# A change to a kernel

A Trainium2 kernel in raw Bass. Each change is traced through the code before it is run; then its result is given, and at the end why.

## The inputs

From the reference program:

~~~python
D_MODEL = 1024
BATCH = 1
SEQ = 512
DEPTH = 1
D_PLE = 256
HEAD_DIM = 64
ROPE_DIM = HEAD_DIM // 4
ROPE_THETA = 500000.0
N_HEADS_A = 8
N_HEADS_B = 8
WIDTH_A = N_HEADS_A * HEAD_DIM
WIDTH_B = N_HEADS_B * HEAD_DIM
N_IDX_HEADS = 8
IDX_DIM = 64
TOPK_MAX = 256
Q_BLOCK = 128
EPS = 1e-6
NEG = -1e30
SPLITS = (WIDTH_A, HEAD_DIM, HEAD_DIM, WIDTH_A,
          N_IDX_HEADS * IDX_DIM, IDX_DIM, N_IDX_HEADS,
          WIDTH_B, WIDTH_B, WIDTH_B, N_HEADS_B, WIDTH_B)
D_IN = sum(SPLITS)
ROPE_THETA_2 = 10000.0
BLOCK = 128
SWA_HEADS = 8
SWA_KV_HEADS = 2
SWA_GROUP = SWA_HEADS // SWA_KV_HEADS
WINDOW = 128
MLA_HEADS = 8
MLA_NOPE_DIM = 64
MLA_ROPE_DIM = 32
MLA_V_DIM = 64
MLA_QK_DIM = MLA_NOPE_DIM + MLA_ROPE_DIM
Q_LORA_RANK = 384
KV_LORA_RANK = 256
D_FF = -(-8 * D_MODEL // (3 * 256)) * 256
IN_WIDTH = int(sum(IN_SIZES))
IN_OFFSETS = [int(v) for v in np.cumsum(IN_SIZES)[:-1]]
_drawn_inputs = setup_inputs
def setup_inputs(seed=0):
    out = dict(first_inputs(seed))
    for name, value in second_inputs(seed + 1).items():
        if name != "x":
            out[name + "_2"] = value
    return out
def setup_inputs(seed=0):
    import zlib
    import numpy as np
    out = dict(_drawn_inputs(seed))
    spreads = {}
    factors = {'g_post': 4.427,
     'g_ple': 4.707,
     'mix_norm_g_2': 8.0,
     'swa_sinks_2': 182.463,
     'q_norm_g_2': 8.0,
     'kv_norm_g_2': 8.0,
     'ffn_norm_g_2': 5.708,
     'final_norm_g_2': 23.931}
    for name, (base, spread) in spreads.items():
        noise = np.random.default_rng([zlib.crc32(name.encode()), seed]).standard_normal(out[name].shape)
        drawn = base * np.exp(spread * noise) if base else spread * noise
        out[name] = __import__('jax').numpy.asarray(drawn.astype(out[name].dtype))
    for name, factor in factors.items():
        out[name] = (out[name] * factor).astype(out[name].dtype)
    return out
~~~

## The kernel

This version passes the check below. Parts that the changes do not touch are left out, as marked.

~~~python
from contextlib import ExitStack
import numpy as np
import concourse.bass as bass
from concourse import mybir
F32 = mybir.dt.float32
F32R = mybir.dt.float32r
BF16 = mybir.dt.bfloat16
ALU = mybir.AluOpType
ACT = mybir.ActivationFunctionType
P = 128
S = 512
NB = S // P
D = 1024
KD = D // P
DH = 64
H = 8
# ... lines 17 to 22 left out
QR, KVR, MR = 384, 256, 32
MQK = DH + MR
# ... lines 25 to 45 left out
def constants():
# ... lines 47 to 61 left out
    for n, half, freqs in (
# ... lines 63 to 65 left out
    ):
        ang = (pos * freqs.astype(f)[None, None, :]).astype(f)
        put("cos" + n, np.cos(ang).reshape(P, NB * half))
        put("sin" + n, np.sin(ang).reshape(P, NB * half))
# ... lines 70 to 83 stand in the diff
            k += size
        units[name] = (first, len(sizes), rows // P, n)
    w1, w2 = "w_in", "w_in_2"
    unit("qi", D, 4, [(w1, O_QI, WA)])
    unit("sm", D, 8, [(w1, O_KI, 72), (w1, O_FB, 8), (w1, O_KA, 128)])
    unit("qb", D, 4, [(w1, O_QB, WA)])
    unit("kb", D, 4, [(w1, O_KB, WA)])
# ... lines 91 to 97 left out
        for n, arr in (("ya", "w_branch_a"), ("yb", "w_branch_b")):
# ... lines 99 to 103 left out
        unit(f"pg{i}", D, 4, [("w_ple_gate", 512 * i, 512)])
    unit("sq", D, 4, [(w2, O2_Q, 512)])
    unit("skv", D, 8, [(w2, O2_KV, 256)])
    unit("ql", D, 4, [(w2, O2_QL, QR)])
# ... lines 108 to 117 stand in the diff
        for n, arr in (("za", "w_o_swa_2"), ("zb", "w_o_mla_2")):
            unit(f"{n}{i}", WA, 4, [(arr, 512 * i, 512)])
    for i in range(2):
        unit(f"wp{i}", D, 4, [("w_out_2", 512 * i, 512)])
# ... lines 122 to 124 left out
    return chunks, units
CHUNKS, UNITS = plan_weights()
# ... lines 127 to 140 left out
ATT = {n: Attn(n, i, k) for i, (n, k) in enumerate((("fox", causal_keys), ("dsa", causal_keys),
                                                    ("swa", band_keys), ("mla", causal_keys)))}
NU = NB * H
SIDE = {"fox": ("ga", "qa"), "dsa": ("m0", "m1"), "swa": ("n0", "n1"), "mla": ("n2", "n3")}
def side_steps(unit, groups):
    first, n, _, _ = UNITS[unit]
    return [(c, j, k) for tiles in groups for c in range(first, first + n) for j in tiles
# ... lines 148 to 158 stand in the diff
    return done + sum(per * max(0, i - start + 1) for start, per in SIDE_TAIL[name])
def side_end(name, tile):
    step = 12 + 4 * (tile % 2) + 16 * (tile // 2)
    return next(i for i in range(NU + 9) if side_count(name, i) >= step)
PAIR_HI_AT, PAIR_LO_AT = {6: 2, 14: 3}, {6: 2, 14: 3}
ROUNDS_KA, ROUNDS_PAIR, ROUNDS_VB, ROUNDS_NEXT = 2, 7, 1, 1
PT_W = NB * (NB + 1)
RING = 5
LAG_R, LAG_T, LAG_HI, LAG_LO, LAG_PV = 2, 4, 4, 5, 8
def plan_banks():
    count = [0] * 8
    use = {}
    def fill(stage, banks):
        use[stage] = []
        for b in banks:
            use[stage].append((b, count[b]))
            count[b] += 1
    four = [0, 1, 2, 3]
# ... lines 177 to 197 left out
    attention("dsa")
    for i, n in enumerate(("m2", "m3", "ya0", "yb0", "ya1", "yb1", "wo0", "wo1")):
        fill(n, ([0, 3, 6, 7], [1, 2, 4, 5])[i % 2])
    fill("e", four + four)
    fill("norm2", [6, 7]); fill("pg0", four); fill("pg1", four)
    fill("norm3", [6, 7])
    fill("sq", four); fill("norm4", [6, 7]); fill("skv", four)
    fill("ql", four); fill("kvl", four)
# ... lines 206 to 215 stand in the diff
    fill("f0", four); fill("norm5", [6, 7])
    for i in range(1, DFF // 256):
        fill(f"f{i}", four)
    fill("xr", list(range(8))); fill("down", list(range(8)))
    return use
USE = plan_banks()
def build(nc, dram, out):
    ctx = ExitStack()
    with ctx:
        def sb(name, shape, dt=F32):
            return ctx.enter_context(nc.sbuf_tensor(name, shape, dt))
        def sem(name):
            return ctx.enter_context(nc.semaphore(name))
        def place(name, offset, shape, dt=F32):
            with ExitStack() as st:
                if offset:
                    st.enter_context(nc.sbuf_tensor("below_" + name, [P, int(offset * 256)], F32))
                return st.enter_context(nc.sbuf_tensor(name, shape, dt))
# ... lines 234 to 295 left out
        pT2 = place("pT2", 0, [P, 2, PT_W, P], F32R)
        tm2 = place("tm2", 16, [P, NB, S])
        sp2 = place("sp2", 24, [P, NB, H, P], F32R)
        sqS = place("sqS", 40, [P, H, S], F32R)
        skv = place("skv", 56, [P, NB, 256])
        kd2 = place("kd2", 60, [P, 2, 2, NB, P], F32R)
        skS = place("skS", 68, [P, 2, 2, S], F32R)
# ... lines 303 to 315 stand in the diff
        oB = place("oB", 20, [P, NB, S])
        sgN0, sgN1, sgN3 = place("sgN0", 115, [P, NB, S]), place("sgN1", 123, [P, NB, S]), place("sgN3", 28, [P, NB, S])
        sgN2 = place("sgN2", 110.5, [P, S])
        gates2 = ([sgN0[:, j, :] for j in range(NB)] + [sgN1[:, j, :] for j in range(NB)]
# ... lines 320 to 336 left out
        filled = [sem(f"filled{i}") for i in range(8)]
        emptied = [sem(f"emptied{i}") for i in range(8)]
        w_landed = [sem(f"w_landed{i}") for i in range(2)]
        w_hi_ready, w_lo_ready, w_used = sem("w_hi_ready"), sem("w_lo_ready"), sem("w_used")
        x_landed = [sem(f"x_landed{i}") for i in range(len(X_PIECES))]
        qi_landed = [sem(f"qi_landed{i}") for i in range(len(W_PIECES))]
        qi_hi, qi_lo = sem("qi_hi"), sem("qi_lo")
        gains_landed, cst_landed, small_landed, p_landed = sem("gains_landed"), sem("cst_landed"), sem("small_landed"), sem("p_landed")
        ones_ready, half_ready = sem("ones_ready"), sem("half_ready")
# ... lines 346 to 352 stand in the diff
        relued = sem("relued")
        qb_scaled = sem("qb_scaled")
        biased, exped = sem("biased"), sem("exped")
        u_mul, u_hi_ready, u_lo_ready = sem("u_mul"), sem("u_hi_ready"), sem("u_lo_ready")
        gate_ready = sem("gate_ready")
        split_hi, split_lo, v_lo_ready = sem("split_hi"), sem("split_lo"), sem("v_lo_ready")
        row_inv, scaled, sinked, p_hi = sem("row_inv"), sem("scaled"), sem("sinked"), sem("p_hi")
        pair_hi_ready, pair_lo_ready = sem("pair_hi_ready"), sem("pair_lo_ready")
        head_landed = [sem(f"head_landed{i}") for i in range(2)]
        mla_hi_ready, mla_lo_ready = sem("mla_hi_ready"), sem("mla_lo_ready")
        x_back, x_stored = sem("x_back"), sem("x_stored")
        sg_ready, z_ready = sem("sg_ready"), sem("z_ready")
        p_hi_ready, p_lo_ready = sem("p_hi_ready"), sem("p_lo_ready")
# ... lines 366 to 372 stand in the diff
        first_half_hi = sem("first_half_hi")
        rows_moved = sem("rows_moved")
        x_dram = nc.dram_tensor("x_scratch", (P, KD * S), F32, kind="Internal").ap()
        cum_dram = nc.dram_tensor("cum_scratch", (H, S), F32, kind="Internal").ap()
        def pair_hi(part, j):
            return ((tQ, tK), (oddQ, oddK))[j % 2][part][:, :].bitcast(F32R)
        def pair_lo(part, j):
            return (qbT, kbT)[part][:, j, :].bitcast(F32R)
# ... lines 381 to 383 left out
        def wait_filled(eng, stage, i):
            b, n = USE[stage][i]
            eng.wait_ge(filled[b], n + 1)
        def wait_emptied(eng, stage, i):
            b, n = USE[stage][i]
            eng.wait_ge(emptied[b], n + 1)
        def bank_of(stage, i):
            return bank[USE[stage][i][0]]
        def empties(ins, stage, i):
            ins.then_inc(emptied[USE[stage][i][0]], 1)
        def wait_used(eng, c):
            if c in LAST_OF:
                wait_filled(eng, LAST_OF[c], len(USE[LAST_OF[c]]) - 1)
            else:
                eng.wait_ge(w_used, sum(1 for i in range(c + 1) if i not in LAST_OF))
# ... lines 399 to 423 left out
            steps_ready, chunks_ready = ((qi_hi, w_hi_ready), (qi_lo, w_lo_ready))[part_]
            ins.then_inc(chunks_ready if k % 4 == 3 else steps_ready, 1)
        def w_view(buf, c):
# ... lines 427 to 434 stand in the diff
        def _(sp_):
            sp_.dma_start(gv[:], dram["gains"]).then_inc(gains_landed, 16)
            xv = dram["xT"].rearrange("(k p) t -> p k t", p=P)
            def load(c):
                if c >= 2:
                    sp_.wait_ge(w_hi_ready, c - 1)
# ... lines 441 to 447 stand in the diff
                sp_.dma_start(cB[:, h % 2, :], cum_dram[h:h + 1, :].broadcast_to([P, S])).then_inc(cum_landed[h % 2], 16)
            def stack_head(h):
                sp_.wait_ge(pair_hi_ready, 2 * (h // 2) + 2)
                sp_.wait_ge(pair_lo_ready, 2 * (h // 2) + 2)
                r = slice(DH * (h % 2), DH * (h % 2) + DH)
                hi, lo = ([f(p, h // 2)[r, :] for p in range(2)] for f in (pair_hi, pair_lo))
                for dst, top, bottom in ((fQ[:, h % 2, :], hi[0], lo[0]), (fK[:, h % 2, 0, :], hi[1], hi[1]),
# ... lines 455 to 461 stand in the diff
                a, b = W_PIECES[i]
                src = dram[arr][0, a * P:b * P, c0:c0 + w].rearrange("(k p) n -> p k n", p=P)
                dst = w_raw[:, a // 4, 512 * (a % 4):512 * (a % 4) + 512 * (b - a)]
                sp_.dma_start(dst.rearrange("p (k n) -> p k n", n=w), src).then_inc(qi_landed[i], 16)
            sp_.dma_start(bfg[:], dram["b_forget"].broadcast_to([P, H])).then_inc(small_landed, 16)
            sp_.dma_start(snk[:, 0, :], dram["swa_sinks_2"].broadcast_to([P, H])).then_inc(small_landed, 16)
            for c in range(2, len(CHUNKS)):
                load(c)
                if c == UNITS["sm"][0]:
                    sp_.dma_start(ident[:], dram["cst"][:, 0:P]).then_inc(cst_landed, 16)
                    sp_.dma_start(cst[:], dram["cst"][:, P:]).then_inc(cst_landed, 16)
                if c == UNITS["vb"][0]:
                    wait_emptied(sp_, "cum", 0)
                    sp_.dma_start(cum_dram, cT[:, :]).then_inc(cum_stored, 16)
                    sp_.wait_ge(cum_stored, 16)
# ... lines 477 to 481 left out
                if c == UNITS["qa"][0]:
                    for h in range(2, H):
                        wait_emptied(sp_, "fox.l", NB * (h - 1) - 1)
                        load_cum(h)
                        stack_head(h)
                if c == UNITS["wo0"][0] + 1:
                    sp_.wait_ge(u_lo_ready, 16)
                    sp_.dma_start(xT[:], xv).then_inc(x_back, 16)
                if c == UNITS["ya0"][0]:
                    sp_.wait_ge(u_lo_ready, 8)
                    sp_.dma_start(pr[:], dram["pT"].rearrange("(k p) t -> p k t", p=P)).then_inc(p_landed, 16)
                if c == UNITS["skv"][0]:
                    sp_.wait_ge(x_new, 16)
                    sp_.dma_start(x_dram, xT[:].rearrange("p k t -> p (k t)")).then_inc(x_stored, 16)
                if c == UNITS["za0"][0]:
                    wait_emptied(sp_, "mla.o", H - 1)
                    sp_.dma_start(xT[:].rearrange("p k t -> p (k t)"), x_dram).then_inc(x_back, 16)
                if c == UNITS["down"][0] + 4:
                    sp_.wait_ge(ff_lo, NF)
                    sp_.dma_start(gfin[:], dram["final_norm_g_2"].broadcast_to([P, D])).then_inc(small_landed, 16)
            for b in range(NB):
                sp_.wait_ge(fin_ready, b + 1)
                sp_.dma_start(out[0, b * P:(b + 1) * P, :], xr[:, b, :]).then_inc(stored, 16)
            sp_.wait_ge(stored, 16 * NB)
        @block.gpsimd
        def _(pool):
# ... lines 508 to 510 left out
            def lo_through(c_end):
                for c in range(next_chunk[0], min(c_end + 1, len(CHUNKS))):
                    n = CHUNKS[c][0] * CHUNKS[c][1]
                    if c == UNITS["pg0"][0] + 1:
                        pool.wait_ge(x_new, 5)
                    if c in BY_DVE:
                        pool.wait_ge(w_lo_ready, c + 1)
                        next_chunk[0] = c + 1
                        continue
                    pool.wait_ge(w_hi_ready, c + 1)
                    pool.tensor_tensor(out=w_lo[:, c % 2, 0:n], in0=w_raw[:, c % 2, 0:n],
                                       in1=w_hi[:, c % 2, 0:n].bitcast(F32), op=ALU.subtract).then_inc(w_lo_ready, 1)
                    next_chunk[0] = c + 1
# ... lines 524 to 529 left out
            def lo_quarter(c, q):
# ... lines 531 to 534 left out
                ins = pool.tensor_tensor(out=w_lo[:, c % 2, at], in0=w_raw[:, c % 2, at],
# ... lines 536 to 539 left out
            def scale_rows(name, sc_):
                a = ATT[name]
                for i in range(NU):
# ... lines 543 to 552 left out
                    if name == "mla" and b >= NB - 2 and h + 2 < H:
                        pool.wait_ge(scaled, a.index * NU + i + 1)
                        split_head(h + 2, (b - NB + 2,))
            def split_pair(j):
                for p, t in enumerate((qbT, kbT)):
                    pool.wait_ge(pair_hi_ready, 2 * j + p + 1)
                    pool.tensor_tensor(out=pair_lo(p, j), in0=t[:, j, :], in1=pair_hi(p, j).bitcast(F32),
# ... lines 560 to 569 stand in the diff
            split_pair(0)
            lo_through(UNITS["ga"][0])
            split_pair(1)
            lo_through(UNITS["ga"][0] + 1)
            scale_rows("fox", sp)
            lo_through(UNITS["m0"][0] + 1)
# ... lines 576 to 584 stand in the diff
        def _(act):
            nxt = [2]
            def hi_through(c_end):
                for c in range(nxt[0], min(c_end + 1, len(CHUNKS))):
                    n = CHUNKS[c][0] * CHUNKS[c][1]
                    act.wait_ge(w_landed[c % 2], landed[c])
                    if c >= 2:
                        wait_used(act, c - 2)
                    act.activation(w_hi[:, c % 2, 0:n], w_raw[:, c % 2, 0:n], ACT.Copy).then_inc(w_hi_ready, 1)
                    nxt[0] = c + 1
            def ahead(unit):
                first, n, _, _ = UNITS[unit]
                hi_through(first + n)
            def evac(stage, i, dst, src=None, scale=1.0):
                wait_filled(act, stage, i)
                src = bank_of(stage, i)[:] if src is None else src
                empties(act.activation(dst, src, ACT.Copy, scale=scale), stage, i)
            def square(n, j, src):
# ... lines 603 to 605 left out
                act.activation(sq[:, j % 2, :], src, ACT.Square).then_inc(sq_ready, 1)
# ... lines 607 to 610 left out
            def hi_half(c, q):
                n = CHUNKS[c][0] * CHUNKS[c][1] // 2
                at = slice(q * n, q * n + n)
                if q == 0:
                    act.wait_ge(w_landed[c % 2], landed[c])
# ... lines 616 to 630 left out
            def exps(name, sc_, pt, rows):
                a = ATT[name]
                scale = MQK ** -0.5 if name == "mla" else DH ** -0.5
                for i in range(NU + LAG_PV + 1):
                    if i > LAG_PV and (i - LAG_PV) % NB == 0:
# ... lines 636 to 639 left out
                        act.activation(rows[:, :], bank_of(name + ".o", h)[DH:P, :], ACT.Copy).then_inc(rows_moved, 1)
                    if LAG_HI <= i < NU + LAG_HI:
# ... lines 642 to 645 left out
                        act.activation(p_views(a, u, pt, 0), t_view(a, u), ACT.Copy).then_inc(p_hi, 1)
# ... lines 647 to 665 left out
            def split_high(tm_, st, n_roped):
                act.wait_ge(roped, n_roped)
                for b in range(NB):
                    act.activation(st[:, b, :, 0:DH], tm_[:, b, :].rearrange("p (h d) -> p h d", h=H),
                                   ACT.Copy).then_inc(split_hi, 1)
# ... lines 671 to 728 left out
            exps("fox", sp, pT, low_rows)
# ... lines 730 to 738 left out
            exps("dsa", sp, pT, low_rows)
# ... lines 740 to 754 left out
            def sums_high(base, y, z_hi, next_y, next_w):
                for t in range(KD):
# ... lines 757 to 761 left out
                    act.activation(z_hi[t], y[:, t, :], ACT.Copy).then_inc(u_hi_ready, 1)
            sums_high(0, yA, z_hi1, "yb1", "wo0")
            for j in range(2):
                act.wait_ge(p_landed, 16)
                act.activation(pH[:, j, :], pr[:, j, :], ACT.Copy).then_inc(p_hi_ready, 1)
# ... lines 767 to 778 left out
            for j in range(KD):
                act.wait_ge(x_new, j + 1)
                act.activation(aH[:, j, :], xT[:, j, :], ACT.Copy).then_inc(a_hi_ready, 1)
# ... lines 782 to 806 left out
            for j in range(KD):
                act.wait_ge(x_new, 8 + j + 1)
                act.activation(aH[:, j, :], xT[:, j, :], ACT.Copy, scale=gv[:, GV["mix"] + j:GV["mix"] + j + 1]).then_inc(a_hi_ready, 1)
# ... lines 810 to 821 left out
            act.wait_ge(roped, 4 + 2 * NB)
# ... lines 823 to 840 left out
            for stage, tiles, dst, g, base in (("t.cq", 3, cqH, "q", 0), ("t.ck", 2, ckH, "kv", 3)):
                for j in range(tiles):
                    wait_filled(act, stage, j)
                    act.activation(dst[:, j, :], bank_of(stage, j)[:], ACT.Copy,
# ... lines 845 to 866 stand in the diff
                act.wait_ge(*att_done("swa" if i < 4 else "mla"))
                act.activation(uH2[:, i, :], o[:, i % 4, :], ACT.Copy).then_inc(u_hi_ready, 1)
                if i == 3:
                    ahead("za0")
            for q in range(8, 16):
                gate_sigmoid(2, q)
            ahead("zb0")
            sums_high(8, yA2, z_hi, "zb1", "wp0")
            for j in range(KD):
# ... lines 876 to 878 left out
                act.activation(aH[:, j, :], xT[:, j, :], ACT.Copy, scale=gv[:, GV["ffn"] + j:GV["ffn"] + j + 1]).then_inc(a_hi_ready, 1)
# ... lines 880 to 882 left out
            for f in range(DFF // 256):
# ... lines 884 to 887 left out
                for j in range(2):
                    t = 2 * f + j
                    act.wait_ge(ff_prod, t + 1)
                    act.activation(fH[:, t, :], fg[:, j, :], ACT.Copy).then_inc(ff_hi, 1)
# ... lines 892 to 903 left out
        def _(dve):
# ... lines 905 to 909 left out
            def once_low(dst, hi, src):
                splits[0] += 1
                dve.wait_ge(split_hi, splits[0])
                dve.tensor_tensor(out=dst, in0=src, in1=hi.bitcast(F32), op=ALU.subtract).then_inc(split_lo, 1)
# ... lines 914 to 937 left out
            def rope(x, shape, half, cos, sin, t0, t1):
# ... lines 939 to 944 left out
                dve.tensor_tensor(out=x2, in0=x2, in1=t1, op=ALU.add).then_inc(roped, 1)
                ropes[0] += 1
                dve.wait_ge(roped, ropes[0])
            def rope_blocks(x, heads, half, which, rp):
                cos, sin = (rope_tab(n + which, half).rearrange("p b (o f) -> p b o f", o=1)
                            .broadcast_to([P, NB, heads, half]) for n in ("cos", "sin"))
                n = NB * heads * half
                t0, t1 = (rp[:, i, 0:n].rearrange("p (b h f) -> p b h f", b=NB, h=heads) for i in range(2))
                rope(x, None, half, cos, sin, t0, t1)
# ... lines 954 to 959 left out
            def evac(stage, i, dst, src=None):
                wait_filled(dve, stage, i)
                empties(dve.tensor_copy(dst, bank_of(stage, i)[:] if src is None else src), stage, i)
# ... lines 963 to 1010 left out
                            gate_tile(SIDE[name][0], j, {"fox": gA[:, j, :], "dsa": gates1[j], "swa": gates2[j],
                                                         "mla": gates2[2 * NB + j]}[name])
            def gate_tile(unit, j, dst):
                wait_filled(dve, unit, j)
                empties(mult(dst, bank_of(unit, j)[:], rB[:]), unit, j)
            def split_pair(j):
                if j >= 2:
                    for h in range(2):
                        dve.wait_ge(head_landed[h], 96 * (j - 1))
                for p, t in enumerate((qbT, kbT)):
                    dve.tensor_copy(pair_hi(p, j), t[:, j, :]).then_inc(pair_hi_ready, 1)
# ... lines 1022 to 1029 stand in the diff
                at = slice(q * n, q * n + n)
                if q == 0:
                    dve.wait_ge(w_lo_ready, c)
                    dve.wait_ge(first_half_hi, BY_DVE.index(c) + 1)
                else:
                    dve.wait_ge(w_hi_ready, c + 1)
                ins = dve.tensor_tensor(out=w_lo[:, c % 2, at], in0=w_raw[:, c % 2, at],
                                        in1=w_hi[:, c % 2, at].bitcast(F32), op=ALU.subtract)
                if q == 1:
                    ins.then_inc(w_lo_ready, 1)
            def split_low(tm_, st):
                for b in range(NB):
                    splits[0] += 1
                    dve.wait_ge(split_hi, splits[0])
                    dve.tensor_tensor(out=st[:, b, :, DH:P], in0=tm_[:, b, :].rearrange("p (h d) -> p h d", h=H),
                                      in1=st[:, b, :, 0:DH].bitcast(F32), op=ALU.subtract).then_inc(split_lo, 1)
            def twice_low(dst, hi, src):
                splits[0] += 2
                dve.wait_ge(split_hi, splits[0])
                for c in range(2):
                    dve.tensor_tensor(out=dst[:, :, c * DH:(c + 1) * DH], in0=src,
                                      in1=hi[:, :, c * DH:(c + 1) * DH].bitcast(F32), op=ALU.subtract).then_inc(split_lo, 1)
            def blend(base, names, y, part, z_hi, z_lo, gates):
                def low(t):
                    dve.wait_ge(u_hi_ready, 2 * base + 8 + t + 1)
                    dve.tensor_tensor(out=z_lo[t], in0=y[:, t, :], in1=z_hi[t].bitcast(F32),
                                      op=ALU.subtract).then_inc(u_lo_ready, 1)
# ... lines 1057 to 1075 left out
            for j in range(KD + 1):
                if j < KD:
                    dve.wait_ge(a_hi_ready, j + 1)
                    dve.scalar_tensor_tensor(out=aL[:, j, :], in0=xT[:, j, :], scalar=gv[:, GV["pre"] + j:GV["pre"] + j + 1],
                                             in1=aH[:, j, :].bitcast(F32), op0=ALU.mult, op1=ALU.subtract).then_inc(a_lo_ready, 1)
# ... lines 1081 to 1179 left out
            for i in range(9):
# ... lines 1181 to 1188 left out
                if i >= 1:
                    dve.wait_ge(u_hi_ready, i)
                    dve.tensor_tensor(out=uL[:, i - 1, :], in0=tmp[:, (i - 1) % 2, :],
                                      in1=uH[:, i - 1, :].bitcast(F32), op=ALU.subtract).then_inc(u_lo_ready, 1)
# ... lines 1193 to 1195 left out
            for j in range(2):
                dve.wait_ge(p_hi_ready, j + 1)
                dve.tensor_tensor(out=pL[:, j, :], in0=pr[:, j, :], in1=pH[:, j, :].bitcast(F32),
                                  op=ALU.subtract).then_inc(p_lo_ready, 1)
# ... lines 1200 to 1211 left out
            def low_x(n, j, gnext):
                dve.wait_ge(a_hi_ready, 8 * n + j + 1)
                g = 1.0 if gnext is None else gv[:, GV[gnext] + j:GV[gnext] + j + 1]
                dve.scalar_tensor_tensor(out=aL[:, j, :], in0=xT[:, j, :], scalar=g, in1=aH[:, j, :].bitcast(F32),
                                         op0=ALU.mult, op1=ALU.subtract).then_inc(a_lo_ready, 1)
# ... lines 1217 to 1256 left out
            rope_blocks(kvl[:, :, KVR:KVR + MR].rearrange("p b (h d) -> p b h d", h=1), 1, 16, "3", rp2)
            for stage, tiles, hi, lo, g, base in (("t.cq", 3, cqH, cqL, "q", 0), ("t.ck", 2, ckH, ckL, "kv", 3)):
                for j in range(tiles):
                    dve.wait_ge(c_hi_ready, base + j + 1)
                    empties(dve.scalar_tensor_tensor(
                        out=lo[:, j, :], in0=bank_of(stage, j)[:], scalar=gv[:, GV[g] + j:GV[g] + j + 1],
                        in1=hi[:, j, :].bitcast(F32), op0=ALU.mult, op1=ALU.subtract), stage, j)
            dve.wait_ge(x_stored, 16)
# ... lines 1265 to 1298 stand in the diff
                if i >= 4:
                    gate_tile("n3", i - 4, gates2[3 * NB + i - 4])
                o = (oA, oB)[i // 4]
                dve.wait_ge(u_hi_ready, 16 + i + 1)
                dve.tensor_tensor(out=uL2[:, i, :], in0=o[:, i % 4, :], in1=uH2[:, i, :].bitcast(F32),
                                  op=ALU.subtract).then_inc(u_lo_ready, 1)
# ... lines 1305 to 1315 left out
            for f in range(DFF // 256):
# ... lines 1317 to 1327 left out
                for j in range(2):
                    t = 2 * f + j
                    dve.wait_ge(ff_hi, t + 1)
                    dve.tensor_tensor(out=fL[:, t, :], in0=fg[:, j, :], in1=fH[:, t, :].bitcast(F32),
                                      op=ALU.subtract).then_inc(ff_lo, 1)
# ... lines 1333 to 1337 left out
            for step in range(NB + 1):
                if step < NB:
                    for half in range(2):
                        i = 2 * step + half
                        part = xr[:, step, 512 * half:512 * half + 512]
                        wait_emptied(dve, "xr", i)
                        wait_filled(dve, "down", i)
                        ins = dve.tensor_tensor(out=part, in0=bank_of("down", i)[:], in1=part, op=ALU.add)
# ... lines 1346 to 1353 left out
        def _(pe):
# ... lines 1355 to 1361 left out
            def gemm(unit, in_hi, in_lo, token_major, in_ready=None, between=None, k_first=0, by_rows=False):
                first, n_chunks, _, _ = UNITS[unit]
                for c in range(first, first + n_chunks):
                    if c != first + n_chunks - 1 or by_rows:
                        for k in range(CHUNKS[c][0]):
                            if between and CHUNKS[c][3] + k == UNITS[unit][2] - 1:
                                between()
                            for j in range(4):
                                part(unit, c, j, in_hi, in_lo, token_major, in_ready, k_first, k, k + 1)
                    else:
                        for j in range(4):
                            part(unit, c, j, in_hi, in_lo, token_major, in_ready, k_first, 0, CHUNKS[c][0])
            def part(unit, c, j, in_hi, in_lo, token_major, in_ready, k_first, k0, k1):
                first, n_chunks, total, n = UNITS[unit]
                if k0 == 0 and j == 0:
                    pe.wait_ge(w_hi_ready, c + 1)
                    pe.wait_ge(w_lo_ready, c + 1)
                if c == first and k0 == 0:
                    open_bank(unit, j)
                out_b = bank_of(unit, j)
                wh, wl = w_view(w_hi, c), w_view(w_lo, c)
                for k in range(k0, k1):
                    kk = CHUNKS[c][3] + k
                    if in_ready and j == 0:
                        in_ready(kk)
                    if isinstance(in_hi, list):
                        ah, al = in_hi[kk], in_lo[kk]
                    else:
                        ah, al = in_hi[:, k_first + kk, :], in_lo[:, k_first + kk, :]
                    if token_major:
                        tok = slice(j * P, (j + 1) * P)
                        o = out_b[:, 0:n]
                        pairs = ((ah[:, tok], wh[:, k, :]), (ah[:, tok], wl[:, k, :]), (al[:, tok], wh[:, k, :]))
                    else:
                        col = slice(j * P, (j + 1) * P)
                        o = out_b[:, :]
                        pairs = ((wh[:, k, col], ah), (wh[:, k, col], al), (wl[:, k, col], ah))
                    for m, (l, r) in enumerate(pairs):
                        ins = pe.matmul(o, l, r, start=(kk == 0 and m == 0), stop=(kk == total - 1 and m == 2),
                                        skip_group_check=True)
                if kk == total - 1:
                    fills(ins, unit, j)
                elif j == 3 and k1 == CHUNKS[c][0]:
                    ins.then_inc(w_used, 1)
# ... lines 1406 to 1420 left out
            def turn_tile(stage, i, src, rows=P):
                o = open_bank(stage, i)
                for b in range(NB):
                    ins = pe.transpose(o[0:rows, b * P:(b + 1) * P], src(b), ident[:])
                fills(ins, stage, i)
            def side(name, at, to):
                units = SIDE[name]
                steps = [(u, *s) for u, groups in zip(units, (((0, 1), (2, 3)), (range(NB),))) for s in side_steps(u, groups)]
                for u, c, j, k in steps[at:to]:
                    part(u, c, j, aH, aL, u == "qa", None, 0, k, k + 1)
            def attention(name, scores, values, sc_, pt, v_stage=None):
                a = ATT[name]
                for i in range(NU + LAG_PV + 1):
# ... lines 1434 to 1449 left out
                    if LAG_T <= i < NU + LAG_T:
# ... lines 1451 to 1455 left out
                        for at, kb in enumerate(p_order(a, h, b)):
                            src = sc_[:, u % RING, (kb - k0) * P:(kb - k0 + 1) * P]
                            ins = pe.transpose(o[:, at * P:(at + 1) * P], src, ident[:])
                        fills(ins, name + ".t", u)
                    if i >= LAG_PV + NB - 1 and (i - LAG_PV + 1) % NB < 2:
                        h, half = (i - LAG_PV + 1) // NB - 1, (i - LAG_PV + 1) % NB
# ... lines 1462 to 1487 left out
            def u_from(stage, n):
                def wait(kk):
                    if stage:
                        wait_emptied(pe, stage, n + kk)
                    else:
                        pe.wait_ge(u_lo_ready, n + kk + 1)
                return wait
# ... lines 1495 to 1520 left out
            first = UNITS["qb"][0]
# ... lines 1522 to 1535 left out
            first = UNITS["kb"][0]
            kb_steps = [(k, j) for k in range(CHUNKS[first][0]) for j in range(NB)]
            def kb(at, to):
# ... lines 1539 to 1568 left out
            first = UNITS["gb"][0]
# ... lines 1570 to 1617 left out
            for j in range(3):
                turn_tile("t.cq", j, lambda b: ql[:, b, j * P:(j + 1) * P])
            pe.wait_ge(ql_scaled, 8)
            for j in range(2):
                turn_tile("t.ck", j, lambda b: kvl[:, b, j * P:(j + 1) * P])
            side("swa", 8, SIDE_FIRST["swa"])
            for j in range(H):
                wait_emptied(pe, "t.sq", j)
            for j in range(4):
# ... lines 1627 to 1660 stand in the diff
                gemm(f"wp{n}", z_hi, z_lo, False, u_from(None, 24))
            first = UNITS["f0"][0]
            for k in range(CHUNKS[first][0]):
                for j in range(NB):
                    part("f0", first, j, aH, aL, False, a_ready(3), 0, k, k + 1)
# ... lines 1666 to 1672 left out
            for i in range(8):
                b, half = i // 2, i % 2
# ... lines 1675 to 1678 left out
            first, n_chunks, _, _ = UNITS["down"]
            for c in range(first, first + n_chunks):
# ... lines 1681 to 1683 left out
                pe.wait_ge(ff_lo, min(2 * (c - first) + 2, NF))
                per = CHUNKS[c][0]
                for i in range(8):
                    b, half = i // 2, i % 2
                    if c == first:
                        open_bank("down", i)
                    tok, col = slice(b * P, (b + 1) * P), slice(512 * half, 512 * half + 512)
# ... lines 1691 to 1702 left out
def kernel(**inputs):
# ... lines 1704 to 1714 left out
    dram = {n: nc.dram_tensor(f"in_{n}", a.shape, mybir.dt.from_np(a.dtype), kind="ExternalInput").ap()
# ... lines 1716 to 1720 left out
~~~

## The check

Each version is built for the chip and then run in the instruction-level simulator with its race detector on. The run must end, and the outputs must be finite and agree with the reference within bounds. A version can fail by a data race, a semaphore race, a deadlock, NaN or inf, wrong values, a read of memory that it has not written, or a refusal by the build. The simulator fills memory that was never written with NaN and refuses most reads of bytes that still belong to an earlier tile.

## Change 1, to the kernel above

~~~diff
--- before.py
+++ after.py
@@ -70,14 +70,14 @@
     return c
 def plan_weights():
     chunks, units = [], {}
-    def unit(name, rows, per, pieces):
-        first, n = len(chunks), sum(w for _, _, w in pieces)
+    def unit(name, rows, per, pieces, heads=1):
+        first, n = len(chunks), heads * sum(w for _, _, w in pieces)
         sizes = per if isinstance(per, list) else [per] * (rows // P // per)
         k = 0
         for size in sizes:
             off, ps = 0, []
             for arr, col, w in pieces:
-                ps.append((arr, k * P, col, w, off))
+                ps.append((arr, k * P, col, w, off, heads))
                 off += w
             assert size * n <= CH
             chunks.append((size, n, ps, k))
@@ -108,10 +108,10 @@
     unit("kvl", D, 4, [(w2, O2_KVL, KVR + MR)])
     for i in range(2):
         unit(f"n{i}", D, 4, [(w2, O2_GA + 512 * i, 512)])
-    for i in range(2):
-        unit(f"uq{i}", QR, 3, [("w_uq_2", 384 * i, 384)])
-    for i in range(2):
-        unit(f"ukv{i}", KVR, 2, [("w_ukv_2", 512 * i, 512)])
+    unit("uqn", QR, 3, [("w_uq_2", 0, DH)], H)
+    unit("uqr", QR, 3, [("w_uq_2", DH, MR)], H)
+    unit("ukn", KVR, 2, [("w_ukv_2", 0, DH)], H)
+    unit("ukv", KVR, 2, [("w_ukv_2", DH, DH)], H)
     for i in range(2, 4):
         unit(f"n{i}", D, 4, [(w2, O2_GA + 512 * i, 512)])
     for i in range(2):
@@ -148,11 +148,11 @@
             for k in range(CHUNKS[c][0])]
 SIDE_ALL, SIDE_FROM = 32, 2
 SIDE_NEXT = {"fox": 38, "dsa": 38, "swa": 36, "mla": 38}
-SIDE_FIRST = {"fox": 8, "dsa": 8, "swa": 10, "mla": 16}
+SIDE_FIRST = {"fox": 8, "dsa": 8, "swa": 10, "mla": 8}
 SIDE_TAIL = {"fox": ((29, 2),), "dsa": ((29, 2),), "swa": ((25, 1), (35, 2)), "mla": ((22, 1),)}
-SIDE_HI = {"fox": (20, 27), "dsa": (20, 27), "swa": (16, 24), "mla": (11, 19)}
+SIDE_HI = {"fox": (20, 27), "dsa": (20, 27), "swa": (16, 24), "mla": (19, 27)}
 SIDE_LO = {"fox": ((20, 21, 22, 23), (27, 28, 29, 30)), "dsa": ((20, 21, 22, 23), (27, 28, 29, 30)),
-           "swa": ((16, 17, 18, 19), (24, 25, 26, 27)), "mla": ((12, 13, 16, 17), (20, 21, 24, 25))}
+           "swa": ((16, 17, 18, 19), (24, 25, 26, 27)), "mla": ((20, 21, 24, 25), (28, 29, 30, 31))}
 def side_count(name, i):
     first = SIDE_FIRST[name]
     done = first + min(SIDE_ALL - first, max(0, i - SIDE_FROM + 1))
@@ -206,10 +206,8 @@
     fill("t.sq", [4, 5, 6, 7] * 2); fill("t.sk", [4, 5, 6, 7])
     fill("t.cq", [4, 5, 6]); fill("t.ck", [7, 3])
     attention("swa")
-    for u in ("uq", "ukv"):
-        fill(f"{u}0", four); fill(f"{u}1", [4, 5, 6, 7])
-    fill("t.mq0", [0, 3, 4, 5]); fill("t.mk0", [6, 7, 0, 3])
-    fill("t.mq1", [4, 5, 6, 7]); fill("t.mk1", [0, 3, 4, 5])
+    fill("t.kr", [6]); fill("uqn", four); fill("uqr", [4, 5, 6, 7])
+    fill("ukn", four); fill("t.mq", [0, 3]); fill("ukv", [4, 5, 6, 7])
     attention("mla")
     for i, n in enumerate(("za0", "zb0", "za1", "zb1", "wp0", "wp1")):
         fill(n, ([0, 3, 6, 7], [1, 2, 4, 5])[i % 2])
@@ -303,13 +301,13 @@
         vsS = place("vsS", 76, [P, 2, NB, 2, DH], F32R)
         sc2 = place("sc2", 92.5, [P, RING, S])
         oA = place("oA", 102.5, [P, NB, S])
-        rp2, rp3 = place("rp2", 102.5, [P, 2, 256]), place("rp3", 98.5, [P, 2, 256])
+        rp2, rp3 = place("rp2", 102.5, [P, 2, 256]), place("rp3", 98.5, [P, 2, 512])
         ql = place("ql", 92.5, [P, NB, QR])
         cqH, cqL = place("cqH", 28, [P, 3, S], F32R), place("cqL", 34, [P, 3, S], F32R)
         kvl = place("kvl", 88, [P, NB, KVR + MR])
         ckH, ckL = place("ckH", 20, [P, 2, S], F32R), place("ckL", 24, [P, 2, S], F32R)
-        mk = [place(f"mk{i}", 6 * i, [P, NB, 4, MQK]) for i in range(2)]
-        uq = [place(f"uq{i}", 92.5 - 80.5 * i, [P, NB, QR]) for i in range(2)]
+        krS = place("krS", 0, [P, S])
+        uqR = place("uqR", 92.5, [P, NB, H * MR])
         mvS = place("mvS", 44, [P, NB, H, 2, DH], F32R)
         mqT, mkT = place("mqT", 60, [P, H, S]), place("mkT", 76, [P, H, S])
         mQ, mK = place("mQ", 28, [P, 2, 2, S], F32R), place("mK", 36, [P, 2, 2, S], F32R)
@@ -346,7 +344,7 @@
         sq_ready, sum_ready, rt_ready = sem("sq_ready"), sem("sum_ready"), sem("rt_ready")
         diag_ready = sem("diag_ready")
         a_hi_ready, a_lo_ready = sem("a_hi_ready"), sem("a_lo_ready")
-        roped, kr_copied = sem("roped"), sem("kr_copied")
+        roped = sem("roped")
         logf_ready, cum_stored = sem("logf_ready"), sem("cum_stored")
         cum_landed = [sem(f"cum_landed{i}") for i in range(2)]
         lf_in, lf_ln = sem("lf_in"), sem("lf_ln")
@@ -366,7 +364,7 @@
         x_new, y_ready = sem("x_new"), sem("y_ready")
         ql_sq, ql_r, ql_scaled = sem("ql_sq"), sem("ql_r"), sem("ql_scaled")
         c_hi_ready, c_lo_ready = sem("c_hi_ready"), sem("c_lo_ready")
-        mk_ready = sem("mk_ready")
+        kr_split, q_roped = sem("kr_split"), sem("q_roped")
         ff_act, ff_prod, ff_hi, ff_lo = sem("ff_act"), sem("ff_prod"), sem("ff_hi"), sem("ff_lo")
         fin_ready, fin_sq, fin_rms, stored = sem("fin_ready"), sem("fin_sq"), sem("fin_rms"), sem("stored")
         dve_step, act_step = sem("dve_step"), sem("act_step")
@@ -427,8 +425,8 @@
             per, n, _, _ = CHUNKS[c]
             return buf[:, c % 2, 0:per * n].rearrange("p (k n) -> p k n", n=n)
         landed, total = [], [0, 0]
-        for c, (_, _, ps, _) in enumerate(CHUNKS):
-            total[c % 2] += 16 * len(ps) if c >= 2 else 0
+        for c, (per, _, ps, _) in enumerate(CHUNKS):
+            total[c % 2] += sum(16 * (per if heads > 1 else 1) for _, _, _, _, _, heads in ps) if c >= 2 else 0
             landed.append(total[c % 2])
         block = ctx.enter_context(nc.Block())
         @block.sync
@@ -441,7 +439,13 @@
                     sp_.wait_ge(w_lo_ready, c - 1)
                 per, n, ps, _ = CHUNKS[c]
                 v = w_view(w_raw, c)
-                for arr, r0, c0, w, off in ps:
+                for arr, r0, c0, w, off, heads in ps:
+                    if heads > 1:
+                        for k in range(per):
+                            rows = dram[arr][0, r0 + k * P:r0 + (k + 1) * P, :].rearrange("p (h d) -> p h d", h=heads)
+                            sp_.dma_start(v[:, k, :].rearrange("p (h d) -> p h d", h=heads),
+                                          rows[:, :, c0:c0 + w]).then_inc(w_landed[c % 2], 16)
+                        continue
                     src = dram[arr][0, r0:r0 + per * P, c0:c0 + w].rearrange("(k p) n -> p k n", p=P)
                     sp_.dma_start(v[:, :, off:off + w], src).then_inc(w_landed[c % 2], 16)
             def load_cum(h):
@@ -455,7 +459,7 @@
                                          (fK[:, h % 2, 1, :], lo[1], lo[1])):
                     sp_.dma_start(dst[0:DH].bitcast(F32), top.bitcast(F32)).then_inc(head_landed[h % 2], 16)
                     sp_.dma_start(dst[DH:P].bitcast(F32), bottom.bitcast(F32)).then_inc(head_landed[h % 2], 16)
-            arr, _, c0, w, _ = CHUNKS[0][2][0]
+            arr, _, c0, w, _, _ = CHUNKS[0][2][0]
             for i in range(len(X_PIECES)):
                 a, b = X_PIECES[i]
                 sp_.dma_start(xT[:, a:b, :], xv[:, a:b, :]).then_inc(x_landed[i], 16)
@@ -560,10 +564,10 @@
                                        op=ALU.subtract).then_inc(pair_lo_ready, 1)
             def split_head(h, parts=(0, 1)):
                 for p in parts:
-                    t, m_ = ((mqT, mQ), (mkT, mK))[p]
+                    t, m_, n = ((mqT, mQ, MQK), (mkT, mK, DH))[p]
                     pool.wait_ge(mla_hi_ready, 2 * h + p + 1)
-                    pool.tensor_tensor(out=m_[0:MQK, h % 2, 1, :], in0=t[0:MQK, h, :],
-                                       in1=m_[0:MQK, h % 2, 0, :].bitcast(F32), op=ALU.subtract).then_inc(mla_lo_ready, 1)
+                    pool.tensor_tensor(out=m_[0:n, h % 2, 1, :], in0=t[0:n, h, :],
+                                       in1=m_[0:n, h % 2, 0, :].bitcast(F32), op=ALU.subtract).then_inc(mla_lo_ready, 1)
                     pool.wait_ge(mla_lo_ready, 2 * h + p + 1)
             lo_through(UNITS["vb"][0] + 1)
             pool.wait_ge(qb_scaled, 8)
@@ -576,9 +580,10 @@
             scale_rows("dsa", sp)
             lo_through(UNITS["n0"][0] + 1)
             scale_rows("swa", sc2)
-            lo_through(UNITS["n2"][0] + 1)
+            lo_through(UNITS["n2"][0])
             for h in range(2):
                 split_head(h)
+            lo_through(UNITS["n2"][0] + 1)
             scale_rows("mla", sc2)
             lo_through(len(CHUNKS) - 1)
         @block.scalar
@@ -845,22 +850,22 @@
                                    scale=gv[:, GV[g] + j:GV[g] + j + 1]).then_inc(c_hi_ready, 1)
             exps("swa", sc2, pT2, low_rows2)
             wait_emptied(act, "swa.t", NU - 1)
-            for i in range(2):
-                ahead(f"uq{i}")
-                for b in range(NB):
-                    evac(f"uq{i}", b, uq[i][:, b, :], src=bank_of(f"uq{i}", b)[:, 0:QR])
-            for i in range(2):
-                ahead(f"ukv{i}")
-                for b in range(NB):
-                    src = bank_of(f"ukv{i}", b)[:].rearrange("p (h d) -> p h d", h=4)
-                    wait_filled(act, f"ukv{i}", b)
-                    act.activation(mk[i][:, b, :, 0:DH], src[:, :, 0:DH], ACT.Copy).then_inc(mk_ready, 1)
-                    act.activation(mvS[:, b, 4 * i:4 * i + 4, 0, :], src[:, :, DH:2 * DH], ACT.Copy).then_inc(split_hi, 1)
+            for u, t in (("uqn", mqT), ("ukn", mkT)):
+                ahead(u)
+                for j in range(NB):
+                    wait_filled(act, u, j)
+                    act.activation(t[0:DH, 2 * j, :], bank_of(u, j)[0:DH, :], ACT.Copy)
+                    empties(act.activation(t[0:DH, 2 * j + 1, :], bank_of(u, j)[DH:P, :], ACT.Copy), u, j)
+                if u == "uqn":
+                    ahead("uqr")
+                    for b in range(NB):
+                        evac("uqr", b, uqR[:, b, :], src=bank_of("uqr", b)[:, 0:H * MR])
+            ahead("ukv")
+            for b in range(NB):
+                wait_filled(act, "ukv", b)
+                act.activation(mvS[:, b, :, 0, :], bank_of("ukv", b)[:].rearrange("p (h d) -> p h d", h=H),
+                               ACT.Copy).then_inc(split_hi, 1)
             hi_through(UNITS["n2"][0] + 1)
-            for i in range(2):
-                for j in range(4):
-                    evac(f"t.mk{i}", j, mkT[0:MQK, 4 * i + j, :], src=bank_of(f"t.mk{i}", j)[0:MQK, :])
-            wait_emptied(act, "t.mq1", 3)
             exps("mla", sc2, pT2, low_rows2)
             for i in range(8):
                 o = (oA, oB)[i // 4]
@@ -1022,8 +1027,8 @@
             def split_head(h):
                 if h >= 2:
                     wait_filled(dve, "mla.l", NB * (h - 1) - 1)
-                for t, m_ in ((mqT, mQ), (mkT, mK)):
-                    dve.tensor_copy(m_[0:MQK, h % 2, 0, :], t[0:MQK, h, :]).then_inc(mla_hi_ready, 1)
+                for t, m_, n in ((mqT, mQ, MQK), (mkT, mK, DH)):
+                    dve.tensor_copy(m_[0:n, h % 2, 0, :], t[0:n, h, :]).then_inc(mla_hi_ready, 1)
             splits = [0]
             def low_half(c, q):
                 n = CHUNKS[c][0] * CHUNKS[c][1] // 2
@@ -1265,34 +1270,45 @@
             softmax("swa", sc2, pT2, lambda h, b: tab("band")[:, P:2 * P] if b == 0 else tab("band"), low_rows2, oA)
             dve.wait_ge(*att_done("swa"))
             wait_emptied(dve, "swa.t", NU - 1)
-            for i in range(2):
-                for b in range(NB):
-                    kr = kvl[:, b, KVR:KVR + MR].rearrange("p (o d) -> p o d", o=1).broadcast_to([P, 4, MR])
-                    ins = dve.tensor_copy(mk[i][:, b, :, DH:MQK], kr)
-                ins.then_inc(kr_copied, 1)
+            evac("t.kr", 0, krS[DH:MQK, :], src=bank_of("t.kr", 0)[0:MR, :])
             for j in range(NB):
                 gate_tile("n1", j, gates2[NB + j])
+            for b in range(NB):
+                wait_emptied(dve, "uqr", b)
+            rope_blocks(uqR[:, :, :].rearrange("p b (h d) -> p b h d", h=H), H, 16, "3", rp3)
+            wait_emptied(dve, "t.kr", 0)
             for i in range(2):
-                for b in range(NB):
-                    wait_emptied(dve, f"uq{i}", b)
-                uq4 = uq[i][:, :, :].rearrange("p b (h d) -> p b h d", h=4)
-                rope_blocks(uq4[:, :, :, DH:MQK], 4, 16, "3", rp3)
+                dve.tensor_copy(mK[DH:MQK, i, 0, :], krS[DH:MQK, :]).then_inc(kr_split, 1)
+            dve.wait_ge(kr_split, 2)
             for i in range(2):
-                for b in range(NB):
-                    splits[0] += 1
-                    dve.wait_ge(split_hi, splits[0])
-                    src = bank_of(f"ukv{i}", b)[:].rearrange("p (h d) -> p h d", h=4)
-                    empties(dve.tensor_tensor(out=mvS[:, b, 4 * i:4 * i + 4, 1, :], in0=src[:, :, DH:2 * DH],
-                                              in1=mvS[:, b, 4 * i:4 * i + 4, 0, :].bitcast(F32), op=ALU.subtract), f"ukv{i}", b)
-            for i in range(2):
-                for j in range(4):
-                    evac(f"t.mq{i}", j, mqT[0:MQK, 4 * i + j, :], src=bank_of(f"t.mq{i}", j)[0:MQK, :])
-                if i == 0:
-                    wait_emptied(dve, "t.mq0", 3)
-                    wait_emptied(dve, "t.mk0", 3)
-                    for h in range(2):
-                        split_head(h)
-            wait_emptied(dve, "t.mk1", 3)
+                dve.tensor_tensor(out=mK[DH:MQK, i, 1, :], in0=krS[DH:MQK, :], in1=mK[DH:MQK, i, 0, :].bitcast(F32),
+                                  op=ALU.subtract).then_inc(kr_split, 1)
+            def q_rope(h):
+                wait_filled(dve, "t.mq", h // 4)
+                ins = dve.tensor_copy(mqT[DH:MQK, h, :], bank_of("t.mq", h // 4)[MR * (h % 4):MR * (h % 4) + MR, :])
+                if h % 4 == 3:
+                    empties(ins, "t.mq", h // 4)
+                else:
+                    ins.then_inc(q_roped, 1)
+            for h in range(2):
+                q_rope(h)
+            for h in range(2):
+                dve.wait_ge(q_roped, h + 1)
+                dve.wait_ge(kr_split, 4)
+                wait_emptied(dve, "uqn", h // 2)
+                wait_emptied(dve, "ukn", h // 2)
+                split_head(h)
+            for h in range(2, H):
+                q_rope(h)
+            for b in range(NB):
+                splits[0] += 1
+                dve.wait_ge(split_hi, splits[0])
+                empties(dve.tensor_tensor(out=mvS[:, b, :, 1, :], in0=bank_of("ukv", b)[:].rearrange("p (h d) -> p h d", h=H),
+                                          in1=mvS[:, b, :, 0, :].bitcast(F32), op=ALU.subtract), "ukv", b)
+            for j in range(NB):
+                wait_emptied(dve, "ukn", j)
+            for half in range(2):
+                wait_emptied(dve, "t.mq", half)
             softmax("mla", sc2, pT2, lambda h, b: tab("causal")[:, (3 - b) * P:4 * P], low_rows2, oB)
             dve.wait_ge(*att_done("mla"))
             for i in range(8):
@@ -1627,34 +1643,25 @@
                 wait_emptied(pe, "t.sk", j)
             attention("swa", stacked(lambda h: sqS[:, h, :], lambda h, m: skS[:, h // 4, m, :]),
                       lambda h, kb: vsS[:, h // 4, kb, :, :], sc2, pT2)
-            def turn_mq(i):
-                pe.wait_ge(roped, 6 + 2 * NB + i)
-                for j in range(4):
-                    turn_tile(f"t.mq{i}", j, lambda b: uq[i][:, b, j * MQK:(j + 1) * MQK], rows=MQK)
-            def turn_mk(i):
-                pe.wait_ge(kr_copied, 2)
-                pe.wait_ge(mk_ready, 4 * i + 4)
-                for j in range(4):
-                    turn_tile(f"t.mk{i}", j, lambda b: mk[i][:, b, j, :], rows=MQK)
-            gemm("uq0", cqH, cqL, True, u_from("t.cq", 0))
-            gemm("uq1", cqH, cqL, True)
-            gemm("ukv0", ckH, ckL, True, u_from("t.ck", 0))
-            gemm("ukv1", ckH, ckL, True)
-            turn_mq(0)
-            side("mla", 0, 4)
-            turn_mk(0)
-            side("mla", 4, 8)
-            turn_mq(1)
-            side("mla", 8, 12)
-            turn_mk(1)
-            side("mla", 12, 16)
-            for j in range(4):
-                wait_emptied(pe, "t.mk1", j)
+            pe.wait_ge(roped, 5 + 2 * NB)
+            turn_tile("t.kr", 0, lambda b: kvl[:, b, KVR:KVR + MR], rows=MR)
+            gemm("uqn", cqH, cqL, False, u_from("t.cq", 0))
+            gemm("uqr", cqH, cqL, True)
+            gemm("ukn", ckH, ckL, False, u_from("t.ck", 0))
+            pe.wait_ge(roped, 6 + 2 * NB)
+            turn_tile("t.mq", 0, lambda b: uqR[:, b, 0:P])
+            first = UNITS["ukv"][0]
+            for j in range(NB):
+                part("ukv", first, j, ckH, ckL, True, None, 0, 0, CHUNKS[first][0])
+                if j == 0:
+                    turn_tile("t.mq", 1, lambda b: uqR[:, b, P:2 * P])
+            side("mla", 0, SIDE_FIRST["mla"])
+            pe.wait_ge(kr_split, 4)
             def mla_scores(h, qs_, ks_):
                 q, k = mQ[0:MQK, h % 2], mK[0:MQK, h % 2]
                 return ((q[:, 0, qs_], k[:, 0, ks_]), (q[:, 0, qs_], k[:, 1, ks_]), (q[:, 1, qs_], k[:, 0, ks_]))
             attention("mla", mla_scores,
-                      lambda h, kb: mvS[:, kb, h, :, :], sc2, pT2, "ukv1")
+                      lambda h, kb: mvS[:, kb, h, :, :], sc2, pT2, "ukv")
             for n, u in enumerate(("za0", "zb0", "za1", "zb1")):
                 gemm(u, uH2, uL2, False, u_from(None, 16 + 4 * (n % 2)), k_first=4 * (n % 2))
             for n in range(2):
~~~

### Trace

1. Hunks in order.
 - `unit(..., heads=1)` widens each piece to a 6-tuple. Units `uq0/uq1/ukv0/ukv1` become `uqn/uqr/ukn/ukv`, still four chunks.
 - mla entries of `SIDE_FIRST` (16 to 8), `SIDE_HI` and `SIDE_LO` change. `SIDE_TAIL` does not.
 - Banks: `t.kr` [6], `uqn` 0-3, `uqr` 4-7, `ukn` 0-3, `t.mq` [0,3], `ukv` 4-7.
 - Buffers `krS`, `uqR` and a wider `rp3` replace `mk` and `uq`. Semaphores `kr_split`, `q_roped` replace `kr_copied`, `mk_ready`.
 - `landed` and `load` issue one DMA per k when heads > 1.
 - Pool: K split narrowed to 64 rows, `lo_through` divided. ACT, DVE and PE: new mla preparation.

2. Weight loads. `uqn` has n = 8*64 = 512 and per = 3, so three DMAs and +48; `landed` adds 16*3. `uqr` has n = 256. `ukn` and `ukv` have n = 512, per = 2, +32 each. The views "p (h d)" with h=8 give d = 96 and 128, and columns DH..DH+MR are the rope part. The next load into the same half waits `w_hi_ready` and `w_lo_ready` c-1, so the shared semaphore is waited at its full total. Chunk parity is unchanged.

3. SBUF in KiB. `uqR` is 92.5-96.5 and `rp3` 98.5-102.5; `oA` begins at 102.5. Both lie in `sc2`, whose swa readers are finished by `wait_emptied(..., "swa.t", NU - 1)`. `krS` 0-2 lies in `pT2`, and DVE waits `att_done("swa")` first. `mkT` 76-92 overlaps `kvl` 88-92.5: ACT writes heads 6 and 7 only after `ukn` fills, and the `t.kr` transposes precede that on PE, where matmuls complete in order. `mK` 36-44 overlaps `cqL` 34-40: the first DVE write to `mK` follows `wait_emptied(dve, "uqr", b)` for all b, so both cq gemms are done. No overlap is left unordered.

4. Rope. `roped` stood at 5+2*NB before mla, as the removed wait `6 + 2 * NB + i` shows. PE waits 5+2*NB for `kvl`, then 6+2*NB for the single new rope. n = 4*8*16 = 512 fits `rp3`'s 512.

5. Query rope rows. `t.mq` half 0 holds columns 0-127 of `uqR`, heads 0-3 at partitions 0, 32, 64, 96. `q_rope(h)` copies 32 rows to 64-95. h=0 and h=1 raise `q_roped` to 1 and 2, matching the waits `h + 1`. h=3 and h=7 empty the bank, and both are waited before softmax. K: two copies, wait 2, two subtractions, wait 4. Both SBUF inputs of the subtraction start at partition 64, so the two-quadrant hazard in the Trainium skill's VectorE page does not arise.

6. Do the preparation stages wait in a circle? DVE takes `t.kr` before `n1`, so bank 6 must not hold `n1`; the fills inside `attention` are left out. Continuing on the printed part: ACT evacuates `uqn`, `uqr`, `ukn`, and `ahead("ukv")` needs only `ukn` filled. `t.mq` 0 needs `ukn` 0 emptied. `ukv` needs `uqr` emptied. Pool reaches `n2[0]` before `split_head`, and PE's eight first steps need only `n2[0]`. No circle is printed here.

7. Values. `mvS` receives head-ordered 64-column values, and `splits` counts four increments against ACT's four. `ukn` tile j holds heads 2j and 2j+1, as ACT copies them. Correct.

8. Side schedule of mla: is each chunk ready before PE needs it? `side_steps` gives 32 steps for `n2`: chunk 0 in steps 0-7 and 16-23, chunk 1 in 8-15 and 24-31. Step 32 is `n3` chunk 0, j=0, k=0.
 `side_count("mla", i)` = 8 + min(24, i-1) + max(0, i-21):
 - i=2: 9. i=17: 24, so `n2[0]` is finished; ACT's conversion at 19 has its buffer.
 - i=22: 29+1 = 30. i=23: 30+2 = 32. i=24: 31+3 = 34. i=25: 32+4 = 36.
 So PE takes steps 32 and 33 in iteration 24.

9. What does step 32 wait for? In `part`, `if k0 == 0 and j == 0` leads to `pe.wait_ge(w_lo_ready, c + 1)` for `n3[0]`. Pool makes that low part in quarters at `SIDE_LO` (20, 21, 24, 25), so the last quarter belongs to Pool's row 25. With the old tables, count(21)=32 and count(22)=33: PE needed it at 22 and Pool had finished at 17. The other heads: fox and dsa finish at 23 and need it at 29; swa finishes at 19 and needs it at 25. The new mla pair is finish at 25, need at 24, with the tail start 22 left unchanged.

10. Can Pool reach row 25 while PE is held in iteration 24? Pool's `scale_rows` goes through `for i in range(NU)`, scaling score rows with the row inverse. Row 25's scores come from PE iteration 25, which follows the blocked wait on PE's in-order queue. If the quarter stands before row 25's own wait, Pool must still have finished row 24, whose inverse DVE makes with `LAG_R = 2`. That suggests DVE's iteration 26, behind scores 25 and 26. The bodies of `scale_rows`, softmax and PE's call of `side` are left out, so the exact place inside an iteration is not seen. `side_end`, which derives completion from `side_count(name, i) >= step`, supports reading the count as PE's progress per iteration.
 On that reading PE waits for Pool's low quarter, and Pool waits for a row that PE has not scored.

11. Second chunk: `n3[1]` begins at step 48. 32 + (i-21) first exceeds 48 at i=38, and its quarters end at 31. Its high part at 27 follows `n2[1]`'s last step at i=23. Only `n3[0]` is late.

12. Weighing. Loads, layouts, rope counts and semaphores close on printed lines. The mla side table does not: `n3[0]` is consumed at iteration 24 and completed at Pool row 25, a cycle on every schedule if the hidden loops follow the table. The forecast is a deadlock in the mla attention; the remaining doubt lies in the unprinted loop bodies.

Verdict before the run: it deadlocks (chance of passing: 17 in 100).

### Result

The version deadlocked.

~~~text
DeadlockException: Deadlock detected!
simulate(): machine quiescent with 8 timeline(s) still parked — deadlock:
  Core 0: PL waits for DVE, DVE waits for ACT, ACT waits for PE, PE waits for PL.
  Core 0: PL is stuck at I-933 (TensorScalarPtr, kernel.py:551): row_inv (Sem163) is 119 and must be >= 120. DVE I-5035 (Reciprocal, kernel.py:995) would add 1, but comes 4 instructions after I-5030, where DVE is stuck; 8 more instructions would add to it.
  Core 0: DVE is stuck at I-5030 (TensorTensor, kernel.py:975): rows_moved (Sem199) is 27 and must be >= 28. ACT I-2369 (Activation, kernel.py:645) would add 1, but ACT is stuck at it; 4 more instructions would add to it.
  Core 0: ACT is stuck at I-2369 (Activation, kernel.py:645): filled0 (Sem100) is 48 and must be >= 49. PE I-10136 (Matmult, kernel.py:1491) would add 1, but comes 12 instructions after I-10123, where PE is stuck; 20 more instructions would add to it.
  Core 0: PE is stuck at I-10123 (EventSemaphore, just before kernel.py:1416): w_lo_ready (Sem119) is 53 and must be >= 54. PL I-943 (TensorTensor, kernel.py:539) would add 1, but comes 7 instructions after I-933, where PL is stuck; 42 more instructions would add to it.
  Core 0: SP is stuck at I-323 (DMACopy, kernel.py:450): w_lo_ready (Sem119) is 53 and must be >= 54. PL I-943 (TensorTensor, kernel.py:539) would add 1, but comes 7 instructions after I-933, where PL is stuck; 42 more instructions would add to it.
~~~

## Trying a fix

Steps 9 and 10 found it: PE waits for `w_lo_ready` 54, `n3[0]`, while Pool stands at `row_inv` 120, mla row 23, before its quarters at 24 and 25. Since `SIDE_HI` needs `n2[0]` used, the tail must start later, and preferably end `n3[0]` before `SIDE_NEXT` 38.

~~~diff
--- before.py
+++ after.py
@@ -150,5 +150,5 @@
 SIDE_NEXT = {"fox": 38, "dsa": 38, "swa": 36, "mla": 38}
 SIDE_FIRST = {"fox": 8, "dsa": 8, "swa": 10, "mla": 8}
-SIDE_TAIL = {"fox": ((29, 2),), "dsa": ((29, 2),), "swa": ((25, 1), (35, 2)), "mla": ((22, 1),)}
+SIDE_TAIL = {"fox": ((29, 2),), "dsa": ((29, 2),), "swa": ((25, 1), (35, 2)), "mla": ((29, 2),)}
 SIDE_HI = {"fox": (20, 27), "dsa": (20, 27), "swa": (16, 24), "mla": (19, 27)}
 SIDE_LO = {"fox": ((20, 21, 22, 23), (27, 28, 29, 30)), "dsa": ((20, 21, 22, 23), (27, 28, 29, 30)),
~~~

Step 32 moves to iteration 29, four after Pool's last quarter at 25. `n3[0]` ends with count 48 at iteration 36, before 38, and `n3[1]` is needed at 37 with its quarters done at 31. The counts now equal those of fox and dsa, which pass. The tail leaves 8 steps for after the loop, as theirs does. The risk is a fault in the new preparation that the deadlock hid, or a left-out line peculiar to mla. Chance of passing: 85 in 100.

The patched version passed the check.

The run confirms the table, though not on a chip. It cures the fault: Pool's last quarter at row 25 now precedes PE's first use at 29. It gives up the tail's steps in iterations 22 to 28; in the failing version those from iteration 24 on were `n3` steps. "the tail must start later" is too strong: `side_count` reaches 24 at 17, and `SIDE_HI` is 19, so an earlier `SIDE_HI` and `SIDE_LO` may serve, untried. What `SIDE_NEXT` does rests on left-out lines.

## Why change 1 failed

A chunk may be consumed in PE's iteration n only if the other engine's last piece of it needs nothing that PE issues after its wait for that chunk, in n or in a later iteration. `w_lo_ready` in `part` and the side tables decide this. Before the change `n3[0]`'s quarters ended at row 17 and its first use came at iteration 22. A chip would hang too: the waits are in the program, and the Trainium skill's page on debugging hangs lists unsatisfiable semaphore waits as a cause.

The trace in hindsight. The forecast was right. Steps 8 and 9 decided it: count 34 at iteration 24 against a last quarter at row 25.

Step 10 reached the ring by a partly wrong link. "Pool waits for a row that PE has not scored" is false: Pool stood at row 23 while PE was already in iteration 24. The missing link that the messages show is `filled0`, then `rows_moved`, then `row_inv`. The step said that it rested on left-out bodies of `scale_rows`, softmax and the call of `side`; the result settles that doubt, since Pool's quarter does come after the blocked row.

Step 11's recount stands for the failing version: 49 first at iteration 38. In the patched version the count first exceeds 48 at 37, still after the quarters that end at 31.

To carry over. When the steps done before a pipelined loop, or the tables that place work inside it, are changed, recompute for each weight chunk the iteration in which PE first consumes it and the row at which the other engine finishes it. Then follow what that engine needs from PE to reach that row, through every engine between.
